# Rescheduling of the MoBA attention in a fused transformer layer: scores and values split, probabilities kept in a reused buffer, projection order changed

A Trainium2 kernel in Tile, reviewed for correctness before it was run.

## The reference

~~~python
import jax, jax.numpy as jnp
from jax import lax
import numpy as np
D_MODEL = 2048
BATCH = 1
SEQ = 256
DEPTH = 1
HEAD_DIM = 128
MLA_HEADS = D_MODEL // (2 * HEAD_DIM)
MOBA_HEADS = D_MODEL // (2 * HEAD_DIM)
MLA_NOPE = 128
MLA_ROPE = 64
MLA_V = 128
KV_RANK = 512
MOBA_BLOCK = 256
MOBA_TOPK = 3
Q_CHUNK = 128
MOBA_Q_CHUNK = 64
PLE_DIM = 256
ROPE_THETA = 10000.0
EPS = 1e-6
NEG = -1e30
D_FF = -(-8 * D_MODEL // (3 * 256)) * 256
MLA_Q_COLS = MLA_HEADS * (MLA_NOPE + MLA_ROPE)
MOBA_W = MOBA_HEADS * HEAD_DIM
MLA_OUT = MLA_HEADS * MLA_V
MIX_WIDTH = MLA_OUT + MOBA_W
IN_COLS = MLA_Q_COLS + KV_RANK + MLA_ROPE + 3 * MOBA_W
kernel_name = "hybrid_mla_moba_parallel_heads"
def rmsnorm(x, g):
    xf = x.astype(jnp.float32)
    y = xf * lax.rsqrt(jnp.mean(xf * xf, axis=-1, keepdims=True) + EPS)
    return (y * g.astype(jnp.float32)).astype(x.dtype)
def rope(x, pos):
    d = x.shape[-1]
    half = d // 2
    inv = ROPE_THETA ** (-(jnp.arange(half, dtype=jnp.float32) * 2.0 / d))
    ang = pos.astype(jnp.float32)[:, :, None, None] * inv
    cos, sin = jnp.cos(ang), jnp.sin(ang)
    x1 = x[..., :half].astype(jnp.float32)
    x2 = x[..., half:].astype(jnp.float32)
    return jnp.concatenate([x1 * cos - x2 * sin, x2 * cos + x1 * sin], axis=-1).astype(x.dtype)
def mla_attention(q_nope, q_pe, k_nope, k_pe, v):
    B, S, H, _ = q_nope.shape
    nc = S // Q_CHUNK
    scale = (MLA_NOPE + MLA_ROPE) ** -0.5
    def to_chunks(t):
        return t.reshape(B, nc, Q_CHUNK, H, t.shape[-1]).transpose(1, 0, 3, 2, 4)
    kn = k_nope.transpose(0, 2, 1, 3)
    vv = v.transpose(0, 2, 1, 3)
    key_idx = jnp.arange(S)
    def step(args):
        qn, qp, c = args
        s = (jnp.einsum('bhqd,bhkd->bhqk', qn, kn, preferred_element_type=jnp.float32)
             + jnp.einsum('bhqr,bkr->bhqk', qp, k_pe, preferred_element_type=jnp.float32)) * scale
        qpos = c * Q_CHUNK + jnp.arange(Q_CHUNK)
        s = jnp.where(key_idx[None, :] <= qpos[:, None], s, NEG)
        prob = jax.nn.softmax(s, axis=-1)
        return jnp.einsum('bhqk,bhkd->bhqd', prob.astype(vv.dtype), vv)
    out = lax.map(step, (to_chunks(q_nope), to_chunks(q_pe), jnp.arange(nc)))
    return out.transpose(1, 0, 3, 2, 4).reshape(B, S, H * MLA_V)
def moba_attention(q, k, v):
    B, S, H, dh = q.shape
    nb = -(-S // MOBA_BLOCK)
    pad = nb * MOBA_BLOCK - S
    scale = dh ** -0.5
    qh = q.transpose(0, 2, 1, 3)
    kp = jnp.pad(k.transpose(0, 2, 1, 3), ((0, 0), (0, 0), (0, pad), (0, 0)))
    vp = jnp.pad(v.transpose(0, 2, 1, 3), ((0, 0), (0, 0), (0, pad), (0, 0)))
    kb = kp.reshape(B, H, nb, MOBA_BLOCK, dh)
    vb = vp.reshape(B, H, nb, MOBA_BLOCK, dh)
    counts = jnp.clip(S - jnp.arange(nb) * MOBA_BLOCK, 1, MOBA_BLOCK).astype(jnp.float32)
    kmean = kb.astype(jnp.float32).sum(axis=3) / counts[:, None]
    gate = jnp.einsum('bhsd,bhnd->bhsn', qh.astype(jnp.float32), kmean)
    qblk = jnp.arange(S) // MOBA_BLOCK
    gate = jnp.where(jnp.arange(nb)[None, :] < qblk[:, None], gate, NEG)
    ksel = min(MOBA_TOPK, nb)
    _, idx = lax.top_k(gate, ksel)
    nc = S // MOBA_Q_CHUNK
    qc_all = qh.reshape(B, H, nc, MOBA_Q_CHUNK, dh).transpose(2, 0, 1, 3, 4)
    ic_all = idx.reshape(B, H, nc, MOBA_Q_CHUNK, ksel).transpose(2, 0, 1, 3, 4)
    bi = jnp.arange(B)[:, None, None, None]
    hi = jnp.arange(H)[None, :, None, None]
    def step(args):
        qc, ic, c = args
        qpos = c * MOBA_Q_CHUNK + jnp.arange(MOBA_Q_CHUNK)
        blk = (c * MOBA_Q_CHUNK) // MOBA_BLOCK
        k_sel = kb[bi, hi, ic]
        v_sel = vb[bi, hi, ic]
        s_sel = jnp.einsum('bhqd,bhqnjd->bhqnj', qc, k_sel, preferred_element_type=jnp.float32) * scale
        valid = jnp.arange(ksel)[None, :] < (qpos // MOBA_BLOCK)[:, None]
        s_sel = jnp.where(valid[:, :, None], s_sel, NEG).reshape(B, H, MOBA_Q_CHUNK, ksel * MOBA_BLOCK)
        k_own = lax.dynamic_slice_in_dim(kp, blk * MOBA_BLOCK, MOBA_BLOCK, axis=2)
        v_own = lax.dynamic_slice_in_dim(vp, blk * MOBA_BLOCK, MOBA_BLOCK, axis=2)
        s_own = jnp.einsum('bhqd,bhjd->bhqj', qc, k_own, preferred_element_type=jnp.float32) * scale
        own_pos = blk * MOBA_BLOCK + jnp.arange(MOBA_BLOCK)
        s_own = jnp.where(own_pos[None, :] <= qpos[:, None], s_own, NEG)
        prob = jax.nn.softmax(jnp.concatenate([s_sel, s_own], axis=-1), axis=-1)
        p_sel = prob[..., :ksel * MOBA_BLOCK].reshape(B, H, MOBA_Q_CHUNK, ksel, MOBA_BLOCK)
        p_own = prob[..., ksel * MOBA_BLOCK:]
        return (jnp.einsum('bhqnj,bhqnjd->bhqd', p_sel.astype(v_sel.dtype), v_sel)
                + jnp.einsum('bhqj,bhjd->bhqd', p_own.astype(v_own.dtype), v_own))
    out = lax.map(step, (qc_all, ic_all, jnp.arange(nc)))
    return out.transpose(1, 0, 3, 2, 4).reshape(B, S, H * dh)
def setup_inputs(seed: int = 0) -> dict:
    key = jax.random.key(seed)
    ks = jax.random.split(key, 20)
    f32 = jnp.float32
    def w(k, shape, fan_in):
        return jax.random.normal(k, shape, f32) * (fan_in ** -0.5)
    def gain(k, shape):
        return 1.0 + 0.02 * jax.random.normal(k, shape, f32)
    x = jax.random.normal(ks[0], (BATCH, SEQ, D_MODEL), f32)
    p = jax.random.normal(ks[1], (DEPTH, BATCH, SEQ, PLE_DIM), f32)
    positions = jnp.broadcast_to(jnp.arange(SEQ, dtype=jnp.int32)[None, :], (BATCH, SEQ))
    return {
        "x": x,
        "p": p,
        "positions": positions,
        "attn_norm": gain(ks[2], (DEPTH, D_MODEL)),
        "w_in": w(ks[3], (DEPTH, D_MODEL, IN_COLS), D_MODEL),
        "kv_norm": gain(ks[4], (DEPTH, KV_RANK)),
        "w_ukv": w(ks[5], (DEPTH, KV_RANK, MLA_HEADS * (MLA_NOPE + MLA_V)), KV_RANK),
        "w_o": w(ks[6], (DEPTH, MIX_WIDTH, D_MODEL), MIX_WIDTH),
        "ffn_norm": gain(ks[7], (DEPTH, D_MODEL)),
        "w_gate": w(ks[8], (DEPTH, D_MODEL, D_FF), D_MODEL),
        "w_up": w(ks[9], (DEPTH, D_MODEL, D_FF), D_MODEL),
        "w_down": w(ks[10], (DEPTH, D_FF, D_MODEL), D_FF),
        "ple_norm": gain(ks[11], (DEPTH, D_MODEL)),
        "w_ple_gate": w(ks[12], (DEPTH, D_MODEL, D_MODEL), D_MODEL),
        "w_ple_proj": w(ks[13], (DEPTH, PLE_DIM, D_MODEL), PLE_DIM),
        "final_norm": gain(ks[14], (D_MODEL,)),
    }
def reference(x, p, positions, attn_norm, w_in, kv_norm, w_ukv, w_o, ffn_norm,
              w_gate, w_up, w_down, ple_norm, w_ple_gate, w_ple_proj, final_norm):
    B, S, _ = x.shape
    splits = [MLA_Q_COLS, MLA_Q_COLS + KV_RANK, MLA_Q_COLS + KV_RANK + MLA_ROPE,
              MLA_Q_COLS + KV_RANK + MLA_ROPE + MOBA_W, MLA_Q_COLS + KV_RANK + MLA_ROPE + 2 * MOBA_W]
    h = x
    for i in range(DEPTH):
        a = rmsnorm(h, attn_norm[i])
        proj = a @ w_in[i]
        q_mla, c_kv, k_pe, q_mb, k_mb, v_mb = jnp.split(proj, splits, axis=-1)
        q_mla = q_mla.reshape(B, S, MLA_HEADS, MLA_NOPE + MLA_ROPE)
        q_nope, q_pe = q_mla[..., :MLA_NOPE], q_mla[..., MLA_NOPE:]
        q_pe = rope(q_pe, positions)
        k_pe = rope(k_pe[:, :, None, :], positions)[:, :, 0, :]
        kv = (rmsnorm(c_kv, kv_norm[i]) @ w_ukv[i]).reshape(B, S, MLA_HEADS, MLA_NOPE + MLA_V)
        k_nope, v_mla = kv[..., :MLA_NOPE], kv[..., MLA_NOPE:]
        out_mla = mla_attention(q_nope, q_pe, k_nope, k_pe, v_mla)
        q_mb = rope(q_mb.reshape(B, S, MOBA_HEADS, HEAD_DIM), positions)
        k_mb = rope(k_mb.reshape(B, S, MOBA_HEADS, HEAD_DIM), positions)
        v_mb = v_mb.reshape(B, S, MOBA_HEADS, HEAD_DIM)
        out_moba = moba_attention(q_mb, k_mb, v_mb)
        h = h + jnp.concatenate([out_mla, out_moba], axis=-1) @ w_o[i]
        f = rmsnorm(h, ffn_norm[i])
        h = h + (jax.nn.silu(f @ w_gate[i]) * (f @ w_up[i])) @ w_down[i]
        g = jax.nn.sigmoid(rmsnorm(h, ple_norm[i]) @ w_ple_gate[i])
        h = h + g * (p[i] @ w_ple_proj[i])
    return rmsnorm(h, final_norm)
_drawn_inputs = setup_inputs
def setup_inputs(seed=0):
    import zlib
    import numpy as np
    out = dict(_drawn_inputs(seed))
    spreads = {}
    factors = {'attn_norm': 8.0, 'kv_norm': 8.0, 'ffn_norm': 4.21, 'ple_norm': 8.0, 'final_norm': 2.786}
    for name, (base, spread) in spreads.items():
        noise = np.random.default_rng([zlib.crc32(name.encode()), seed]).standard_normal(out[name].shape)
        drawn = base * np.exp(spread * noise) if base else spread * noise
        out[name] = __import__('jax').numpy.asarray(drawn.astype(out[name].dtype))
    for name, factor in factors.items():
        out[name] = (out[name] * factor).astype(out[name].dtype)
    return out
~~~

## The kernel before

This version read memory that it had not written, or went out of bounds:

~~~text
RuntimeError: Attempt to read data for sbuf tensor oBh_2110 (id: 261) accessed memory that's potentially conflicting with
  - ckvT_515 (line 316, id: 78)
~~~

~~~python
from contextlib import ExitStack
import concourse.bass as bass
import concourse.tile as tile
from concourse import mybir
from concourse._compat import with_exitstack
F32 = mybir.dt.float32
F32R = mybir.dt.float32r
BF = mybir.dt.bfloat16
I32 = mybir.dt.int32
AF = mybir.ActivationFunctionType
ALU = mybir.AluOpType
AX = mybir.AxisListType
PSUM = bass.MemoryType.PSUM
SEQ, D = 256, 2048
NT = SEQ // 128
KD = D // 128
HM, HB = 8, 8
NOPE, ROPE, DH = 128, 64, 128
RANK, PLE, DFF = 512, 256, 5632
C_KV = HM * (NOPE + ROPE)
C_PE = C_KV + RANK
C_QB = C_PE + ROPE
C_KB = C_QB + HB * DH
C_VB = C_KB + HB * DH
EPS = 1e-6
NEG = -1e30
MAGIC = 12582912.0
TWO_PI = 6.283185307179586
@with_exitstack
def kernel_body(ctx, tc, x, p, positions, attn_norm, w_in, kv_norm, w_ukv, w_o, ffn_norm,
                             w_gate, w_up, w_down, ple_norm, w_ple_gate, w_ple_proj, final_norm,
                             inv_freq, out):
    nc = tc.nc
    ctx.enter_context(tc.manual_schedule())
    const = ctx.enter_context(tc.tile_pool(name="const", bufs=1))
    wpool = ctx.enter_context(tc.tile_pool(name="wpool", bufs=3))
    big = ctx.enter_context(tc.tile_pool(name="big", bufs=1))
    work = ctx.enter_context(tc.tile_pool(name="work", bufs=2))
    small = ctx.enter_context(tc.tile_pool(name="small", bufs=2))
    psa = ctx.enter_context(tc.tile_pool(name="psa", bufs=4, space=PSUM))
    pso = ctx.enter_context(tc.tile_pool(name="pso", bufs=4, space=PSUM))
    def obank():
        return pso.tile([128, 512], F32, name="o", tag="o")
    grow = const.tile([52, 128], F32, name="grow")
    for g, r0, n in ((attn_norm, 0, 16), (kv_norm, 16, 4), (ffn_norm, 20, 16), (ple_norm, 36, 16)):
        nc.scalar.dma_start(grow[r0:r0 + n], g.rearrange("o (k q) -> (o k) q", q=128))
    posr = const.tile([NT, 128], I32, name="posr")
    nc.scalar.dma_start(posr, positions.rearrange("o (t q) -> (o t) q", q=128))
    inv = const.tile([128, 64], F32, name="inv")
    nc.scalar.dma_start(inv, bass.AP(tensor=inv_freq.tensor, offset=inv_freq.offset, ap=[[0, 128], [1, 64]]))
    jp = const.tile([128, 128], I32, name="jp")
    nc.gpsimd.iota(jp, pattern=[[1, 128]], base=0, channel_multiplier=-1)
    ident = const.tile([128, 128], F32, name="ident")
    nc.vector.tensor_scalar(ident, jp, 0.0, None, op0=ALU.is_equal)
    mask = const.tile([128, 384], F32, name="mask")
    nc.vector.memset(mask[:, 128:256], 0.0)
    nc.vector.tensor_scalar(mask[:, 0:128], jp, 0.0, NEG, op0=ALU.is_gt, op1=ALU.mult)
    nc.vector.tensor_scalar(mask[:, 256:384], jp, 0.0, NEG, op0=ALU.is_gt, op1=ALU.mult)
    gb = obank()
    nc.tensor.transpose(gb[:, 0:52], grow, ident[:52, :52])
    gain = const.tile([128, 52], F32, name="gain")
    nc.vector.tensor_copy(gain, gb[:, 0:52])
    G_ATT, G_KV, G_FFN, G_PLE = 0, 16, 20, 36
    aT = [big.tile([128, KD, SEQ], F32R, name=f"aT{i}") for i in range(2)]
    xt = big.tile([128, NT, D], F32, name="x", tag="xh")
    x_v = x.rearrange("b (t q) d -> q (b t) d", q=128)
    def load_x(dst, j):
        nc.sync.dma_start(dst[:, :, j * 512:(j + 1) * 512], x_v[:, :, j * 512:(j + 1) * 512])
    def split_psum(hi, lo, ps, scale=None):
        if scale is None:
            nc.scalar.copy(hi, ps)
            nc.vector.tensor_tensor(lo, ps, hi.bitcast(F32), op=ALU.subtract)
        else:
            nc.scalar.mul(hi, ps, scale)
            nc.vector.scalar_tensor_tensor(lo, ps, scale, hi.bitcast(F32), op0=ALU.mult, op1=ALU.subtract)
    def act_transpose(src, k0, g0, dst, kd0=None):
        kd0 = k0 if kd0 is None else kd0
        b = obank()
        for i in range(2):
            for t in range(NT):
                nc.tensor.transpose(b[:, (2 * i + t) * 128:(2 * i + t + 1) * 128],
                                    src[:, t, (k0 + i) * 128:(k0 + i + 1) * 128], ident)
        for i in range(2):
            split_psum(dst[0][:, kd0 + i, :], dst[1][:, kd0 + i, :], b[:, i * 256:(i + 1) * 256],
                       gain[:, g0 + k0 + i:g0 + k0 + i + 1])
    def square_sum(src, acc):
        junk = work.tile([128, 512], BF, name="junk", tag="junk")
        nc.scalar.activation(junk, src, AF.Square, accum_out=acc)
    def make_rstd(ss, n, name):
        v = small.tile([128, NT], F32, name="rs_v", tag="rs_v")
        nc.vector.tensor_reduce(v, ss, axis=AX.X, op=ALU.add)
        nc.vector.tensor_scalar(v, v, 1.0 / n, EPS, op0=ALU.mult, op1=ALU.add)
        s = small.tile([128, NT], F32, name="rs_s", tag="rs_s")
        nc.scalar.activation(s, v, AF.Sqrt)
        y = small.tile([128, NT], F32, name="rs_y", tag="rs_y")
        nc.vector.reciprocal(y, s)
        e = small.tile([128, NT], F32, name="rs_e", tag="rs_e")
        nc.vector.tensor_tensor(e, y, y, op=ALU.mult)
        nc.vector.tensor_tensor(e, e, v, op=ALU.mult)
        nc.vector.tensor_scalar(e, e, -0.5, 1.5, op0=ALU.mult, op1=ALU.add)
        r = const.tile([128, NT], F32, name=name)
        nc.vector.tensor_tensor(r, y, e, op=ALU.mult)
        return r
    units = []
    class Unit:
        pass
    def group(name, srcs, ks, chunks, lhs, evac, pool=None, bank_order=None):
        pairs = [ks[i:i + 2] for i in range(0, len(ks), 2)]
        st = {"banks": None}
        for i, pr in enumerate(pairs):
            u = Unit()
            u.name, u.srcs, u.ks, u.chunks, u.lhs, u.st = name, srcs, pr, chunks, lhs, st
            u.first, u.last, u.evac, u.pool = i == 0, i == len(pairs) - 1, evac, pool
            u.order = bank_order or [(c, t) for c in range(len(chunks)) for t in range(NT)]
            u.idx = i
            units.append(u)
    raw, whi, wlo = {}, {}, {}
    def load(i):
        if i >= len(units):
            return
        u = units[i]
        n = sum(c1 - c0 for _, c0, c1 in u.srcs)
        r = wpool.tile([128, 2, n], F32, name="raw", tag="raw")
        o = 0
        for w, c0, c1 in u.srcs:
            k0 = u.ks[0]
            nc.sync.dma_start(r[:, :, o:o + c1 - c0],
                              w[k0 * 128:(k0 + 2) * 128, c0:c1].rearrange("(k q) c -> q k c", q=128))
            o += c1 - c0
        raw[i] = r
    def split(i):
        if i >= len(units):
            return
        n = sum(c1 - c0 for _, c0, c1 in units[i].srcs)
        r = raw.pop(i)
        whi[i] = wpool.tile([128, 2, n], F32R, name="whi", tag="whi")
        wlo[i] = wpool.tile([128, 2, n], F32R, name="wlo", tag="wlo")
        nc.scalar.copy(whi[i], r)
        nc.vector.tensor_tensor(wlo[i], r, whi[i].bitcast(F32), op=ALU.subtract)
    def product(i):
        u = units[i]
        if u.first:
            u.st["banks"] = {}
            for ct in u.order:
                u.st["banks"][ct] = psa.tile([128, 512], F32, name="acc", tag="acc") if u.pool is None else obank()
        h, l = whi.pop(i), wlo.pop(i)
        for c, t in u.order:
            c0, c1 = u.chunks[c]
            b = u.st["banks"][c, t][:, 0:c1 - c0]
            for kk, k in enumerate(u.ks):
                xh, xl = u.lhs(k, t)
                nc.tensor.matmul(b, xh, h[:, kk, c0:c1], start=u.first and kk == 0, stop=False)
                nc.tensor.matmul(b, xl, h[:, kk, c0:c1], start=False, stop=False)
                nc.tensor.matmul(b, xh, l[:, kk, c0:c1], start=False, stop=u.last and kk == 1)
            if u.last:
                u.evac(c, t, c0, c1, b)
    tasks = []
    def add(gen, wait=0):
        tasks.append([wait, gen])
    def step():
        for tk in list(tasks):
            if tk[0] > 0:
                tk[0] -= 1
                continue
            try:
                d = next(tk[1])
                tk[0] = (d or 1) - 1
            except StopIteration:
                tasks.remove(tk)
    def lhs_of(tiles):
        return lambda k, t: (tiles[0][:, k, t * 128:(t + 1) * 128], tiles[1][:, k, t * 128:(t + 1) * 128])
    cos = const.tile([128, NT, 64], F32, name="cos")
    sin = const.tile([128, NT, 64], F32, name="sin")
    def rotary_tables():
        posf = const.tile([NT, 128], F32, name="posf")
        nc.vector.tensor_copy(posf, posr)
        b = obank()
        nc.tensor.transpose(b[:, 0:NT], posf, ident[:NT, :NT])
        pos = const.tile([128, NT], F32, name="pos")
        nc.vector.tensor_copy(pos, b[:, 0:NT])
        scr = work.tile([128, 4, NT, 64], F32, name="ra", tag="ra", bufs=1)
        ang, n, nh, pr = (scr[:, i] for i in range(4))
        eng = nc.vector
        for t in range(NT):
            eng.tensor_scalar(ang[:, t], inv, pos[:, t:t + 1], None, op0=ALU.mult)
        eng.tensor_scalar(n, ang, 1.0 / TWO_PI, MAGIC, op0=ALU.mult, op1=ALU.add)
        eng.tensor_scalar(n, n, MAGIC, None, op0=ALU.subtract)
        eng.tensor_scalar(nh, n, 1.0 / 2048.0, MAGIC, op0=ALU.mult, op1=ALU.add)
        eng.tensor_scalar(nh, nh, MAGIC, 2048.0, op0=ALU.subtract, op1=ALU.mult)
        eng.tensor_tensor(n, n, nh, op=ALU.subtract)
        import numpy as np
        rest, parts = TWO_PI, []
        for _ in range(3):
            c = float(np.floor(rest / 2.0 ** (np.floor(np.log2(rest)) - 10)) * 2.0 ** (np.floor(np.log2(rest)) - 10))
            parts.append(c)
            rest -= c
        parts.append(float(np.float32(rest)))
        for c in parts:
            for m in (nh, n):
                eng.scalar_tensor_tensor(ang, m, -c, ang, op0=ALU.mult, op1=ALU.add)
        PI = 3.1415925
        eng.tensor_scalar(ang, ang, PI, -PI, op0=ALU.min, op1=ALU.max)
        nc.scalar.activation(sin, ang, AF.Sin)
        eng.tensor_scalar(pr, ang, -1.0, None, op0=ALU.mult)
        eng.tensor_tensor(pr, pr, ang, op=ALU.max)
        eng.tensor_scalar(pr, pr, -1.0, TWO_PI / 4.0, op0=ALU.mult, op1=ALU.add)
        nc.scalar.activation(cos, pr, AF.Sin)
    def rope(x1, x2, cs, sn, shape, o1=None, o2=None):
        n = 1
        for s in shape[1:]:
            n *= s
        names = "abc"[:len(shape) - 1]
        pat = f"q ({' '.join(names)}) -> q {' '.join(names)}"
        kw = {m: s for m, s in zip(names, shape[1:])}
        a = work.tile([128, 512], F32, name="ra", tag="ra", bufs=1)
        b = work.tile([128, 512], F32, name="rb", tag="rb", bufs=1)
        a, b = a[:, :n].rearrange(pat, **kw), b[:, :n].rearrange(pat, **kw)
        o1 = x1 if o1 is None else o1
        o2 = x2 if o2 is None else o2
        tt = nc.vector.tensor_tensor
        tt(a, x1, sn, op=ALU.mult)
        tt(b, x2, sn, op=ALU.mult)
        tt(o1, x1, cs, op=ALU.mult)
        tt(o1, o1, b, op=ALU.subtract)
        tt(o2, x2, cs, op=ALU.mult)
        tt(o2, o2, a, op=ALU.add)
    kpeT = const.tile([128, SEQ], F32, name="kpeT")
    def head(scale, qT, kT, v, oT, qpe=None):
        s = obank()
        for q, c0, nk in ((0, 0, 128), (1, 128, 256)):
            nc.tensor.matmul(s[:, c0:c0 + nk], qT[:, q * 128:(q + 1) * 128], kT[:, 0:nk],
                             start=True, stop=qpe is None)
            if qpe is not None:
                qp, r0 = qpe
                nc.tensor.matmul(s[:, c0:c0 + nk], qp[r0:r0 + 64, q * 128:(q + 1) * 128],
                                 kpeT[r0:r0 + 64, 0:nk], start=False, stop=True)
        P = work.tile([128, 384], F32, name="P", tag="P")
        nc.vector.scalar_tensor_tensor(P, s[:, 0:384], scale, mask, op0=ALU.mult, op1=ALU.add)
        nm = small.tile([128, 2], F32, name="nm", tag="nm")
        sm = small.tile([128, 2], F32, name="sm", tag="sm")
        cols = ((0, 128), (128, 384))
        for q, (c0, c1) in enumerate(cols):
            nc.vector.tensor_reduce(nm[:, q:q + 1], P[:, c0:c1], axis=AX.X, op=ALU.max, negate=True)
        for q, (c0, c1) in enumerate(cols):
            nc.scalar.activation(P[:, c0:c1], P[:, c0:c1], AF.Exp, bias=nm[:, q:q + 1],
                                 accum_out=sm[:, q:q + 1])
        ri = small.tile([128, 2], F32, name="ri", tag="ri")
        nc.vector.reciprocal(ri, sm)
        for q, (c0, c1) in enumerate(cols):
            nc.vector.tensor_scalar(P[:, c0:c1], P[:, c0:c1], ri[:, q:q + 1], None, op0=ALU.mult)
        yield 2
        b = obank()
        for i in range(3):
            nc.tensor.transpose(b[:, i * 128:(i + 1) * 128], P[:, i * 128:(i + 1) * 128], ident)
        pT = work.tile([128, 384], F32, name="pT", tag="pT")
        nc.scalar.copy(pT, b[:, 0:384])
        yield 1
        o = obank()
        nc.tensor.matmul(o[:, 0:256], v(0), pT[:, 0:256], start=True, stop=False)
        nc.tensor.matmul(o[:, 128:256], v(1), pT[:, 256:384], start=False, stop=True)
        split_psum(oT[0], oT[1], o[:, 0:256])
    def heads(gens):
        for g in gens:
            add(g)
            yield 1
    S = {}
    ssx = const.tile([128, NT, 4], F32, name="ssx")
    ssc = const.tile([128, NT, 1], F32, name="ssc")
    def x_piece(j):
        act_transpose(xt, 4 * j, G_ATT, aT)
        act_transpose(xt, 4 * j + 2, G_ATT, aT)
    def prologue():
        x_piece(0)
        yield 1
        rotary_tables()
        x_piece(1)
        for t in range(NT):
            square_sum(xt[:, t, 0:512], ssx[:, t, 0:1])
        yield 2
        x_piece(2)
        for t in range(NT):
            square_sum(xt[:, t, 512:1024], ssx[:, t, 1:2])
        yield 2
        x_piece(3)
        for j in (2, 3):
            for t in range(NT):
                square_sum(xt[:, t, j * 512:(j + 1) * 512], ssx[:, t, j:j + 1])
        yield 1
        S["rx"] = make_rstd(ssx, D, "rx")
    def stage_tile(n):
        return big.tile([128, NT, n], F32, name="stage", tag="stage")
    def evac_scaled(dst, rstd):
        def f(c, t, c0, c1, b):
            if "d" not in S or S["d"][0] is not dst:
                S["d"] = (dst, dst())
            nc.scalar.mul(S["d"][1][:, t, c0:c1], b, S[rstd][:, t:t + 1])
        return f
    def evac_group(key, alloc, rstd, after):
        left = {"n": None}
        def f(c, t, c0, c1, b):
            if left["n"] is None:
                left["n"] = len(S["nbanks"])
                S[key] = alloc()
            nc.scalar.mul(S[key][:, t, c0:c1], b, S[rstd][:, t:t + 1])
            left["n"] -= 1
            if left["n"] == 0:
                after()
        return f
    def cs_b(tab, t, nh, half):
        src = tab[:, t, ::(64 // half)] if half != 64 else tab[:, t, :]
        return src[:, None, :].to_broadcast([128, nh, half])
    def after_ga():
        def g():
            st = S["ga"]
            S["qpe"] = big.tile([128, 2, 1024], F32, name="qpe", tag="f1l")
            ckt = big.tile([128, 2, 4, SEQ], F32R, name="ckvT", tag="f1h")
            ck = [ckt[:, 0], ckt[:, 1]]
            S["ckvT"] = ck
            for t in range(NT):
                square_sum(st[:, t, 0:512], ssc[:, t, 0:1])
            kp = work.tile([128, NT, 2, 64], F32, name="kp", tag="kp", bufs=1)
            pe = st[:, :, 512:576]
            for i in range(2):
                rope(pe[:, :, 0:32], pe[:, :, 32:64], cos[:, :, ::2], sin[:, :, ::2], [128, NT, 32],
                     kp[:, :, i, 0:32], kp[:, :, i, 32:64])
            yield 1
            S["rc"] = make_rstd(ssc, RANK, "rc")
            act_transpose(st, 0, G_KV, ck)
            act_transpose(st, 2, G_KV, ck)
            yield 1
            b = obank()
            for t in range(NT):
                nc.tensor.transpose(b[:, t * 128:(t + 1) * 128], kp[:, t].rearrange("q a b -> q (a b)"), ident)
            nc.scalar.copy(kpeT, b[:, 0:256])
        add(g())
    def transpose_heads(src, col, n, dst):
        for i0 in range(0, n, 2):
            b = obank()
            for i in range(2):
                for t in range(NT):
                    nc.tensor.transpose(b[:, (2 * i + t) * 128:(2 * i + t + 1) * 128],
                                        src[:, t, col(i0 + i):col(i0 + i) + 128], ident)
            nc.scalar.copy(dst[:, i0:i0 + 2, :], b.rearrange("q (a s) -> q a s", a=2))
            yield 1
    def qk_tile():
        if "qk" not in S:
            S["qk"] = [big.tile([128, 8, SEQ], F32, name=f"qk{i}", tag=f"f2{'hl'[i]}") for i in range(2)]
        return S["qk"]
    def after_q_mla(half):
        def g():
            st = S["q"]
            qk = qk_tile()
            qp = S["qpe"][:, half, 0:512].rearrange("q (t h r) -> q t h r", t=NT, h=4)
            qpT = S["qpe"][:, half, 512:1024].rearrange("q (h s) -> q h s", h=2)
            S["qpT", half] = qpT
            s4 = st.rearrange("q t (h r) -> q t h r", h=4)
            for t in range(NT):
                rope(s4[:, t, :, 128:160], s4[:, t, :, 160:192], cs_b(cos, t, 4, 32), cs_b(sin, t, 4, 32),
                     [128, 4, 32], qp[:, t, :, 0:32], qp[:, t, :, 32:64])
            yield 1
            yield from transpose_heads(st, lambda i: i * 192, 4, qk[0][:, 4 * half:4 * half + 4])
            b = obank()
            for j in range(2):
                for t in range(NT):
                    nc.tensor.transpose(b[:, (2 * j + t) * 128:(2 * j + t + 1) * 128],
                                        qp[:, t, 2 * j:2 * j + 2, :].rearrange("q a b -> q (a b)"), ident)
            nc.scalar.copy(qpT, b.rearrange("q (h s) -> q h s", h=2))
        add(g())
    def after_kv(half):
        def g():
            st = S["kv", half]
            qk = S["qk"]
            yield 1
            yield from transpose_heads(st, lambda i: i * 256, 4, qk[1][:, 4 * half:4 * half + 4])
            yield 1
            gens = []
            for i in range(4):
                hh = 4 * half + i
                gens.append(head((NOPE + ROPE) ** -0.5, qk[0][:, hh], qk[1][:, hh],
                                 lambda kt, i=i: st[:, kt, i * 256 + 128:i * 256 + 256],
                                 (S["oM"][0][:, hh, :], S["oM"][1][:, hh, :]),
                                 (S["qpT", half][:, i // 2], 64 * (i % 2))))
            yield from heads(gens)
        add(g())
    def after_qk_moba(half):
        def g():
            st = S["qkb"]
            qk = S["qk"] if half == 0 else S["qk"]
            s8 = st.rearrange("q t (h r) -> q t h r", r=128)
            for t in range(NT):
                rope(s8[:, t, :, 0:64], s8[:, t, :, 64:128], cs_b(cos, t, 8, 64), cs_b(sin, t, 8, 64), [128, 8, 64])
                yield 1
            yield from transpose_heads(st, lambda i: i * 128, 4, qk[0][:, 4 * half:4 * half + 4])
            yield from transpose_heads(st, lambda i: 512 + i * 128, 4, qk[1][:, 4 * half:4 * half + 4])
            S["moba", half] = True
            if half == 1:
                yield from moba_heads(1)
        add(g())
    def parts_tile(name, slot):
        return [big.tile([128, 8, SEQ], F32R, name=name + s, tag=f"f{slot}{s}") for s in "hl"]
    def moba_heads(half):
        if "oB" not in S:
            S["oB"] = parts_tile("oB", 1)
        v = S["vb"]
        gens = []
        for i in range(4):
            hh = 4 * half + i
            gens.append(head(DH ** -0.5, S["qk"][0][:, hh], S["qk"][1][:, hh],
                             lambda kt, hh=hh: v[:, kt, hh * 128:(hh + 1) * 128],
                             (S["oB"][0][:, hh, :], S["oB"][1][:, hh, :])))
        yield from heads(gens)
    def after_v_moba():
        def g():
            yield 1
            yield from moba_heads(0)
        add(g())
    def simple_evac(key, alloc, rstd, after, nb=4):
        left = {"n": nb}
        def f(c, t, c0, c1, b):
            if left["n"] == nb:
                S[key] = alloc()
            nc.scalar.mul(S[key][:, t, c0:c1], b, S[rstd][:, t:t + 1])
            left["n"] -= 1
            if left["n"] == 0:
                after()
        return f
    wi, wu, wo = w_in[0], w_ukv[0], w_o[0]
    K16 = list(range(KD))
    C2 = [(0, 512), (512, 1024)]
    a_l = lhs_of(aT)
    def kv_alloc(half):
        if "uv" not in S:
            S["uv"] = big.tile([128, 2, NT, 1024], F32, name="uv", tag="xh")
        return S["uv"][:, half]
    def oM_alloc():
        S["oM"] = parts_tile("oM", 0)
    oM_alloc()
    def ck_l(k, t):
        return lhs_of(S["ckvT"])(k, t)
    group("ga", [(wi, C_KV, C_QB)], K16, [(0, 288), (288, 576)], a_l,
          simple_evac("ga", lambda: stage_tile(576), "rx", after_ga))
    group("q0", [(wi, 0, 768)], K16, [(0, 384), (384, 768)], a_l,
          simple_evac("q", lambda: stage_tile(768), "rx", lambda: after_q_mla(0)))
    group("u0", [(wu, 0, 1024)], [0, 1, 2, 3], C2, ck_l,
          simple_evac(("kv", 0), lambda: kv_alloc(0), "rc", lambda: after_kv(0)))
    group("q1", [(wi, 768, 1536)], K16, [(0, 384), (384, 768)], a_l,
          simple_evac("q", lambda: stage_tile(768), "rx", lambda: after_q_mla(1)))
    group("u1", [(wu, 1024, 2048)], [0, 1, 2, 3], C2, ck_l,
          simple_evac(("kv", 1), lambda: kv_alloc(1), "rc", lambda: after_kv(1)))
    group("qk0", [(wi, C_QB, C_QB + 512), (wi, C_KB, C_KB + 512)], K16, C2, a_l,
          simple_evac("qkb", lambda: stage_tile(1024), "rx", lambda: after_qk_moba(0)))
    group("v", [(wi, C_VB, C_VB + 1024)], K16, C2, a_l,
          simple_evac("vb", lambda: big.tile([128, NT, 1024], F32, name="vb", tag="vb"), "rx", after_v_moba))
    group("qk1", [(wi, C_QB + 512, C_KB), (wi, C_KB + 512, C_VB)], K16, C2, a_l,
          simple_evac("qkb", lambda: stage_tile(1024), "rx", lambda: after_qk_moba(1)))
    def o_l(k, t):
        tl = S["oM"] if k < 8 else S["oB"]
        return lhs_of(tl)(k % 8, t)
    ssh = const.tile([128, NT, 4], F32, name="ssh")
    ssp = const.tile([128, NT, 4], F32, name="ssp")
    ssf = const.tile([128, NT, 4], F32, name="ssf")
    def add_evac(col0, ss, after):
        left = {"n": 4}
        def f(c, t, c0, c1, b):
            h = S["h"]
            hs = h[:, t, col0 + c0:col0 + c1]
            nc.vector.tensor_tensor(hs, hs, b, op=ALU.add)
            if ss is not None:
                q = (col0 + c0) // 512
                square_sum(hs, ss[:, t, q:q + 1])
            left["n"] -= 1
            if left["n"] == 0 and after is not None:
                after()
        return f
    def norm_half(k0, g0, ss=None, name=None):
        def after():
            def g():
                for k in range(k0, k0 + 8, 2):
                    act_transpose(S["h"], k, g0, aT)
                    if k == k0 and ss is not None:
                        S[name] = make_rstd(ss, D, name)
                    if k % 4 == 2:
                        yield 1
            add(g())
        return after
    group("wo0", [(wo, 0, 1024)], K16, C2, o_l, add_evac(0, ssh, norm_half(0, G_FFN)))
    group("wo1", [(wo, 1024, 2048)], K16, C2, o_l, add_evac(1024, ssh, norm_half(8, G_FFN, ssh, "rf")))
    ffT = {}
    def gate_evac(ci, n, is_last):
        def f(c, t, c0, c1, b):
            if "ff" not in S:
                S["ff"] = stage_tile(1024)
            st = S["ff"][:, t, c0:c1]
            nc.scalar.activation(st, b, AF.Sigmoid, scale=S["rf"][:, t:t + 1])
            nc.vector.scalar_tensor_tensor(st, b, S["rf"][:, t:t + 1], st, op0=ALU.mult, op1=ALU.mult)
        return f
    def up_evac(ci, n, nb):
        left = {"n": nb}
        def f(c, t, c0, c1, b, off=0):
            st = S["ff"][:, t, c0 - off:c1 - off]
            nc.vector.scalar_tensor_tensor(st, b, S["rf"][:, t:t + 1], st, op0=ALU.mult, op1=ALU.mult)
            left["n"] -= 1
            if left["n"] == 0:
                add(ff_transpose(ci, n, S.pop("ff")))
        return f
    def ff_transpose(ci, n, st):
        tl = ffT[ci] = parts_tile("ffT", ci % 3)
        for k in range(0, n // 128, 2):
            b = obank()
            for i in range(2):
                for t in range(NT):
                    nc.tensor.transpose(b[:, (2 * i + t) * 128:(2 * i + t + 1) * 128],
                                        st[:, t, (k + i) * 128:(k + i + 1) * 128], ident)
            split_psum(tl[0][:, k:k + 2, :], tl[1][:, k:k + 2, :], b.rearrange("q (a s) -> q a s", a=2))
            if k % 4 == 2:
                yield 1
    def ff_l(k, t):
        ci, kk = divmod(k, 8)
        return lhs_of(ffT[ci])(kk, t)
    wg, wup, wd = w_gate[0], w_up[0], w_down[0]
    def ffn_chunk(ci):
        c0 = ci * 1024
        if c0 + 1024 <= DFF:
            group(f"g{ci}", [(wg, c0, c0 + 1024)], K16, C2, a_l, gate_evac(ci, 1024, False))
            group(f"u{ci}", [(wup, c0, c0 + 1024)], K16, C2, a_l, up_evac(ci, 1024, 4))
        else:
            ge, ue = gate_evac(ci, 512, True), up_evac(ci, 512, 2)
            def both(c, t, a0, a1, b):
                if c == 0:
                    ge(c, t, a0, a1, b)
                else:
                    ue(c, t, a0, a1, b, 512)
            group(f"gu{ci}", [(wg, c0, DFF), (wup, c0, DFF)], K16, C2, a_l, both)
    for ci in range(3):
        ffn_chunk(ci)
    for hc in range(2):
        group(f"da{hc}", [(wd, hc * 1024, hc * 1024 + 1024)], list(range(24)), C2, ff_l, add_evac(hc * 1024, None, None))
    for ci in range(3, 6):
        ffn_chunk(ci)
    for hc in range(2):
        group(f"db{hc}", [(wd, hc * 1024, hc * 1024 + 1024)], list(range(24, 44)), C2, ff_l,
              add_evac(hc * 1024, ssp, norm_half(8 * hc, G_PLE, ssp if hc else None, "rp")))
    def p_l(k, t):
        return lhs_of([ffT[5][0][:, 4:6], ffT[5][1][:, 4:6]])(k, t)
    p_v = p[0, 0].rearrange("(t q) e -> q t e", q=128)
    def p_load():
        st = work.tile([128, NT, PLE], F32, name="ra", tag="ra", bufs=1)
        nc.sync.dma_start(st, p_v)
        fg = big.tile([128, D], F32, name="fg", tag="vb")
        S["fg"] = fg
        nc.sync.dma_start(fg, bass.AP(tensor=final_norm.tensor, offset=final_norm.offset, ap=[[0, 128], [1, D]]))
        yield 3
        b = obank()
        for i in range(2):
            for t in range(NT):
                nc.tensor.transpose(b[:, (2 * i + t) * 128:(2 * i + t + 1) * 128],
                                    st[:, t, i * 128:(i + 1) * 128], ident)
        split_psum(ffT[5][0][:, 4:6], ffT[5][1][:, 4:6], b.rearrange("q (a s) -> q a s", a=2))
    wpg, wpp = w_ple_gate[0], w_ple_proj[0]
    PE_B = {}
    def pe_evac(hc):
        def f(c, t, c0, c1, b):
            PE_B[hc, c, t] = b
        return f
    def pg_evac(hc):
        def f(c, t, c0, c1, b):
            if "sg" not in S:
                S["sg"] = stage_tile(1024)
            st = S["sg"][:, t, c0:c1]
            col = hc * 1024 + c0
            hs = S["h"][:, t, col:col + 512]
            nc.scalar.activation(st, b, AF.Sigmoid, scale=S["rp"][:, t:t + 1])
            nc.vector.tensor_tensor(st, st, PE_B[hc, c, t], op=ALU.mult)
            nc.vector.tensor_tensor(hs, hs, st, op=ALU.add)
            square_sum(hs, ssf[:, t, col // 512:col // 512 + 1])
            if (c, t) == (1, 1):
                S.pop("sg")
        return f
    for hc in range(2):
        group(f"pg{hc}", [(wpg, hc * 1024, hc * 1024 + 1024)], K16, C2, a_l, pg_evac(hc))
        pos_pe = len(units) - 4
        group(f"pe{hc}", [(wpp, hc * 1024, hc * 1024 + 1024)], [0, 1], C2, p_l, pe_evac(hc), pool="o")
        units.insert(pos_pe, units.pop())
    def reload_x():
        S["h"] = big.tile([128, NT, D], F32, name="h", tag="xh")
        for j in range(4):
            load_x(S["h"], j)
        yield 1
    load_x(xt, 0)
    load(0)
    load(1)
    load_x(xt, 1)
    load(2)
    load_x(xt, 2)
    load_x(xt, 3)
    split(0)
    pro = prologue()
    next(pro)
    split(1)
    add(pro)
    for i, u in enumerate(units):
        load(i + 3)
        split(i + 2)
        if u.name == "qk1" and u.idx == 2:
            add(reload_x())
        if u.name == "db0" and u.idx == 4:
            add(p_load())
        step()
        product(i)
    rfin = make_rstd(ssf, D, "rfin")
    out_v = out.rearrange("b (t q) d -> q (b t) d", q=128)
    for t in range(NT):
        for c in range(2):
            sl = slice(c * 1024, (c + 1) * 1024)
            nc.vector.scalar_tensor_tensor(S["h"][:, t, sl], S["h"][:, t, sl], rfin[:, t:t + 1], S["fg"][:, sl],
                                           op0=ALU.mult, op1=ALU.mult)
            nc.sync.dma_start(out_v[:, t, sl], S["h"][:, t, sl])
_INS = ["x", "p", "positions", "attn_norm", "w_in", "kv_norm", "w_ukv", "w_o", "ffn_norm", "w_gate", "w_up",
        "w_down", "ple_norm", "w_ple_gate", "w_ple_proj", "final_norm"]
def kernel(**inputs):
    import numpy as np
    import concourse.bacc as bacc
    from concourse.bass_utils import run_bass_kernel_spmd
    nc = bacc.Bacc("TRN2", target_bir_lowering=False, num_devices=1)
    arrays, args = {}, []
    for name in _INS:
        a = np.ascontiguousarray(inputs[name])
        arrays[f"in_{name}"] = a
        args.append(nc.dram_tensor(f"in_{name}", a.shape, mybir.dt.from_np(a.dtype), kind="ExternalInput").ap())
    inv = (10000.0 ** (-(np.arange(64, dtype=np.float64) * 2.0 / 128.0))).astype(np.float32).reshape(1, 64)
    arrays["in_inv_freq"] = inv
    args.append(nc.dram_tensor("in_inv_freq", inv.shape, mybir.dt.from_np(inv.dtype), kind="ExternalInput").ap())
    o = nc.dram_tensor("out_h", (1, SEQ, D), F32, kind="ExternalOutput").ap()
    with tile.TileContext(nc) as tc:
        kernel_body(tc, *args, o)
    r = run_bass_kernel_spmd(nc, [arrays], core_ids=[0])
    return r.results[0]["out_h"]
~~~

## The change

The change makes every attention output ready before the output projection reads it. The projection order becomes q/k first half, q/k second half, then v. MoBA scores and softmax run while later projections stream, and the transposed probabilities of all eight heads stay in one tile that takes the `xh` slot after the MLA values. Once v is evacuated, the eight value products run two per step under the MLA half of `wo0`, and x is reloaded into the same slot for the residual. Counter `done` is there to hold back the qk overwrite and the MoBA heads until the MLA heads that they must follow have been emitted, and `doneB` to hold back each value product until its head's probabilities have been emitted.

~~~diff
--- before.py
+++ after.py
@@ -224,18 +224,18 @@
         tt(o1, o1, b, op=ALU.subtract)
         tt(o2, x2, cs, op=ALU.mult)
         tt(o2, o2, a, op=ALU.add)
     kpeT = const.tile([128, SEQ], F32, name="kpeT")
-    def head(scale, qT, kT, v, oT, qpe=None):
+    def scores(scale, qT, kT, qpe, pT):
         s = obank()
         for q, c0, nk in ((0, 0, 128), (1, 128, 256)):
             nc.tensor.matmul(s[:, c0:c0 + nk], qT[:, q * 128:(q + 1) * 128], kT[:, 0:nk],
                              start=True, stop=qpe is None)
             if qpe is not None:
                 qp, r0 = qpe
                 nc.tensor.matmul(s[:, c0:c0 + nk], qp[r0:r0 + 64, q * 128:(q + 1) * 128],
                                  kpeT[r0:r0 + 64, 0:nk], start=False, stop=True)
-        P = work.tile([128, 384], F32, name="P", tag="P")
+        P = work.tile([128, 384], F32, name="P", tag="P", bufs=3)
         nc.vector.scalar_tensor_tensor(P, s[:, 0:384], scale, mask, op0=ALU.mult, op1=ALU.add)
         nm = small.tile([128, 2], F32, name="nm", tag="nm")
         sm = small.tile([128, 2], F32, name="sm", tag="sm")
         cols = ((0, 128), (128, 384))
@@ -247,24 +247,39 @@
         ri = small.tile([128, 2], F32, name="ri", tag="ri")
         nc.vector.reciprocal(ri, sm)
         for q, (c0, c1) in enumerate(cols):
             nc.vector.tensor_scalar(P[:, c0:c1], P[:, c0:c1], ri[:, q:q + 1], None, op0=ALU.mult)
-        yield 2
+        yield 1
         b = obank()
         for i in range(3):
             nc.tensor.transpose(b[:, i * 128:(i + 1) * 128], P[:, i * 128:(i + 1) * 128], ident)
-        pT = work.tile([128, 384], F32, name="pT", tag="pT")
-        nc.scalar.copy(pT, b[:, 0:384])
-        yield 1
+        nc.scalar.copy(pT(), b[:, 0:384])
+    def values(v, pT, oT):
         o = obank()
         nc.tensor.matmul(o[:, 0:256], v(0), pT[:, 0:256], start=True, stop=False)
         nc.tensor.matmul(o[:, 128:256], v(1), pT[:, 256:384], start=False, stop=True)
         split_psum(oT[0], oT[1], o[:, 0:256])
-    def heads(gens):
-        for g in gens:
-            add(g)
-            yield 1
-    S = {}
+    def head_mla(half, i):
+        hh = 4 * half + i
+        st = S["kv", half]
+        t = []
+        def alloc():
+            t.append(work.tile([128, 384], F32, name="pT", tag="pT"))
+            return t[0]
+        yield from scores((NOPE + ROPE) ** -0.5, S["qk"][0][:, hh], S["qk"][1][:, hh],
+                          (S["qpT", half][:, i // 2], 64 * (i % 2)), alloc)
+        yield 1
+        values(lambda kt: st[:, kt, i * 256 + 128:i * 256 + 256], t[0],
+               (S["oM"][0][:, hh, :], S["oM"][1][:, hh, :]))
+        S["done"] += 1
+    def head_moba(hh):
+        def alloc():
+            if "pTb" not in S:
+                S["pTb"] = big.tile([128, 8, 384], F32, name="pTb", tag="xh")
+            return S["pTb"][:, hh]
+        yield from scores(DH ** -0.5, S["qk"][0][:, hh], S["qk"][1][:, hh], None, alloc)
+        S["doneB"] += 1
+    S = {"done": 0, "doneB": 0}
     ssx = const.tile([128, NT, 4], F32, name="ssx")
     ssc = const.tile([128, NT, 1], F32, name="ssc")
     def x_piece(j):
         act_transpose(xt, 4 * j, G_ATT, aT)
@@ -288,25 +303,8 @@
         yield 1
         S["rx"] = make_rstd(ssx, D, "rx")
     def stage_tile(n):
         return big.tile([128, NT, n], F32, name="stage", tag="stage")
-    def evac_scaled(dst, rstd):
-        def f(c, t, c0, c1, b):
-            if "d" not in S or S["d"][0] is not dst:
-                S["d"] = (dst, dst())
-            nc.scalar.mul(S["d"][1][:, t, c0:c1], b, S[rstd][:, t:t + 1])
-        return f
-    def evac_group(key, alloc, rstd, after):
-        left = {"n": None}
-        def f(c, t, c0, c1, b):
-            if left["n"] is None:
-                left["n"] = len(S["nbanks"])
-                S[key] = alloc()
-            nc.scalar.mul(S[key][:, t, c0:c1], b, S[rstd][:, t:t + 1])
-            left["n"] -= 1
-            if left["n"] == 0:
-                after()
-        return f
     def cs_b(tab, t, nh, half):
         src = tab[:, t, ::(64 // half)] if half != 64 else tab[:, t, :]
         return src[:, None, :].to_broadcast([128, nh, half])
     def after_ga():
@@ -372,48 +370,49 @@
             qk = S["qk"]
             yield 1
             yield from transpose_heads(st, lambda i: i * 256, 4, qk[1][:, 4 * half:4 * half + 4])
             yield 1
-            gens = []
             for i in range(4):
-                hh = 4 * half + i
-                gens.append(head((NOPE + ROPE) ** -0.5, qk[0][:, hh], qk[1][:, hh],
-                                 lambda kt, i=i: st[:, kt, i * 256 + 128:i * 256 + 256],
-                                 (S["oM"][0][:, hh, :], S["oM"][1][:, hh, :]),
-                                 (S["qpT", half][:, i // 2], 64 * (i % 2))))
-            yield from heads(gens)
+                add(head_mla(half, i))
+                yield 1
         add(g())
     def after_qk_moba(half):
         def g():
             st = S["qkb"]
-            qk = S["qk"] if half == 0 else S["qk"]
+            qk = S["qk"]
             s8 = st.rearrange("q t (h r) -> q t h r", r=128)
             for t in range(NT):
                 rope(s8[:, t, :, 0:64], s8[:, t, :, 64:128], cs_b(cos, t, 8, 64), cs_b(sin, t, 8, 64), [128, 8, 64])
+            yield 1
+            while S["done"] < 4 + 4 * half:
                 yield 1
-            yield from transpose_heads(st, lambda i: i * 128, 4, qk[0][:, 4 * half:4 * half + 4])
-            yield from transpose_heads(st, lambda i: 512 + i * 128, 4, qk[1][:, 4 * half:4 * half + 4])
-            S["moba", half] = True
-            if half == 1:
-                yield from moba_heads(1)
+            q = transpose_heads(st, lambda i: i * 128, 4, qk[0][:, 4 * half:4 * half + 4])
+            k = transpose_heads(st, lambda i: 512 + i * 128, 4, qk[1][:, 4 * half:4 * half + 4])
+            for _ in zip(q, k):
+                yield 1
+            while S["done"] < 8:
+                yield 1
+            for i in range(4):
+                add(head_moba(4 * half + i))
+                if i == 1:
+                    yield 1
         add(g())
     def parts_tile(name, slot):
         return [big.tile([128, 8, SEQ], F32R, name=name + s, tag=f"f{slot}{s}") for s in "hl"]
-    def moba_heads(half):
-        if "oB" not in S:
-            S["oB"] = parts_tile("oB", 1)
-        v = S["vb"]
-        gens = []
-        for i in range(4):
-            hh = 4 * half + i
-            gens.append(head(DH ** -0.5, S["qk"][0][:, hh], S["qk"][1][:, hh],
-                             lambda kt, hh=hh: v[:, kt, hh * 128:(hh + 1) * 128],
-                             (S["oB"][0][:, hh, :], S["oB"][1][:, hh, :])))
-        yield from heads(gens)
     def after_v_moba():
         def g():
-            yield 1
-            yield from moba_heads(0)
+            S["oB"] = parts_tile("oB", 1)
+            v = S["vb"]
+            for hh in range(8):
+                while S["doneB"] <= hh:
+                    yield 1
+                values(lambda kt: v[:, kt, hh * 128:(hh + 1) * 128], S["pTb"][:, hh],
+                       (S["oB"][0][:, hh, :], S["oB"][1][:, hh, :]))
+                if hh % 2 == 1:
+                    yield 1
+            S["h"] = big.tile([128, NT, D], F32, name="h", tag="xh")
+            for j in range(4):
+                load_x(S["h"], j)
         add(g())
     def simple_evac(key, alloc, rstd, after, nb=4):
         left = {"n": nb}
         def f(c, t, c0, c1, b):
@@ -448,12 +447,12 @@
     group("u1", [(wu, 1024, 2048)], [0, 1, 2, 3], C2, ck_l,
           simple_evac(("kv", 1), lambda: kv_alloc(1), "rc", lambda: after_kv(1)))
     group("qk0", [(wi, C_QB, C_QB + 512), (wi, C_KB, C_KB + 512)], K16, C2, a_l,
           simple_evac("qkb", lambda: stage_tile(1024), "rx", lambda: after_qk_moba(0)))
+    group("qk1", [(wi, C_QB + 512, C_KB), (wi, C_KB + 512, C_VB)], K16, C2, a_l,
+          simple_evac("qkb", lambda: stage_tile(1024), "rx", lambda: after_qk_moba(1)))
     group("v", [(wi, C_VB, C_VB + 1024)], K16, C2, a_l,
           simple_evac("vb", lambda: big.tile([128, NT, 1024], F32, name="vb", tag="vb"), "rx", after_v_moba))
-    group("qk1", [(wi, C_QB + 512, C_KB), (wi, C_KB + 512, C_VB)], K16, C2, a_l,
-          simple_evac("qkb", lambda: stage_tile(1024), "rx", lambda: after_qk_moba(1)))
     def o_l(k, t):
         tl = S["oM"] if k < 8 else S["oB"]
         return lhs_of(tl)(k % 8, t)
     ssh = const.tile([128, NT, 4], F32, name="ssh")
@@ -580,13 +579,8 @@
         group(f"pg{hc}", [(wpg, hc * 1024, hc * 1024 + 1024)], K16, C2, a_l, pg_evac(hc))
         pos_pe = len(units) - 4
         group(f"pe{hc}", [(wpp, hc * 1024, hc * 1024 + 1024)], [0, 1], C2, p_l, pe_evac(hc), pool="o")
         units.insert(pos_pe, units.pop())
-    def reload_x():
-        S["h"] = big.tile([128, NT, D], F32, name="h", tag="xh")
-        for j in range(4):
-            load_x(S["h"], j)
-        yield 1
     load_x(xt, 0)
     load(0)
     load(1)
     load_x(xt, 1)
@@ -600,10 +594,8 @@
     add(pro)
     for i, u in enumerate(units):
         load(i + 3)
         split(i + 2)
-        if u.name == "qk1" and u.idx == 2:
-            add(reload_x())
         if u.name == "db0" and u.idx == 4:
             add(p_load())
         step()
         product(i)
~~~

## The check

The check is the build for the chip, then a run in the instruction-level simulator with its race detector on. The run must end, and the outputs must be finite and agree with the reference within bounds. The ways it can end:

A. it passes
B. a data race: two accesses to the same memory (SBUF, PSUM or DRAM) that nothing orders, a PSUM bank conflict among them
C. a semaphore race: a wait that different increments can meet, or an increment or clear that is not ordered with a wait and can change what the wait sees
D. deadlock or hang: instructions wait on each other for ever, whether the build finds the cycle, the simulator stops, or the run times out
E. NaN or inf turns up in an output or on the way
F. wrong values: finite, but they differ from the reference by more than the check allows
G. a read of memory that was never written or still holds another tile's data, or an access out of bounds
H. the build refuses the kernel: no space, an operand or instruction that the hardware rules do not allow, or a check of the builder such as low-precision accumulation
I. the chip stops the program with an error

## The review, before the run

Emission order decides everything here: `step()` advances each task once per unit, then `product(i)` is emitted. The unit numbers are ga 0-7, q0 8-15, u0 16-17, q1 18-25, u1 26-27, qk0 28-35, qk1 36-43, v 44-51, wo0 52-59, wo1 60-67.

**oB, the tile in the earlier error.** v is evacuated in product 51, so `after_v_moba` first runs at step 52. It emits heads 0-1, 2-3, 4-5 and 6-7 at steps 52 to 55. `o_l` reads `S["oB"]` from k=8, which is product 56. All eight heads are written by then. The loop `while S["doneB"] <= hh` never waits, because doneB is 8 at step 50. The f1 slots are free: `ckvT` is last read in product 27 and `qpe` by the scores of MLA head 7 at step 36.

**MLA heads.** `after_kv(0)` adds heads at steps 22-25, and `done` reaches 4 at step 28. `after_kv(1)` adds heads at 32-35, and the values of heads 4 to 7 come at 35-38, so `done` is 8 at step 38. `qpT` is complete at steps 19 and 29, before the scores at 23 and 33.

**qk reuse.** MoBA half 0 overwrites `qk[...][:, 0:4]` at steps 37-38, with MLA heads 0-3 finished at 28. MLA heads 4-7 use the other columns. Half 1 overwrites `[:, 4:8]` at 45-46, after `done` is 8. `zip(q, k)` ends on the exhausted q with k suspended after its last transpose, so no transpose is lost.

**xh slot (x, uv, pTb, h).** x is last read at step 4 and uv is first written in product 17. uv is last read at step 38 and `pTb` first written at step 41, behind `while S["done"] < 8`. pTb is last read at step 55 and h loaded at 56. `add_evac` needs h in product 59. Each new owner follows the old owner's readers, so a slot wait points backwards and forms no cycle.

**stage.** The first-half qkb is last read at step 38 and replaced in product 43. The second half is last read at 46, and the next use is product 75.

**P, pT and PSUM.** P lives from one step to the next; finishing heads precede new ones in the task list, and three slots cover it. pT has one producer and one consumer a step apart, with values emitted before the next head's copy. The 4+4 PSUM tiles fill the eight banks. Other `obank` tiles are drained promptly; the `pe` units hold four until the `pg` evacuation, when no task requests one.

**Space.** const is about 7.0 KB, wpool 73,728, big 114,688, work 14,848 and small 448 bytes, in all about 210,700 bytes per partition. The SBUF page of the Trainium skill gives about 208 KiB usable, or 212,992. The third P slot fits with roughly 2.3 KB left. This is a narrow margin.

**Code after wo0, which the earlier error leaves unproven.** aT is rewritten at 60-61 and 68-69, before products 68 and 72 read the respective halves. ffT chunks 0, 1 and 2 take f0, f1 and f2 after oM, oB and qk are dead. Chunks 3-5 follow da1. The p columns `ffT[5][...][:, 4:6]` are written at step 187 and read at unit 204. `rf` and `rp` exist before their evacuations.

**Accumulation.** In `values`, the first matmul starts columns 0:256 and the second adds columns 128:256 with `start=False`, on bits that the first set. In `scores`, the second start comes after the first region is complete. This fits the PSUM page's rule that a start clears bits, not data.

**Maths.** With S=256 and one MoBA block, no selected block is valid, so causal own-block attention is correct. The mask, scale, head columns, duplicated `kpeT` rows and deferred rstd agree with the reference. NEG gives exp 0. Weights and projection activations use hi/lo F32R splits; attention uses F32. The large gains make softmax sharp, so numerics deserve the least trust: the LUT functions, `accum_out`, and an `inv_freq` rounded from float64.

Chances: A 0.80, B 0.03, C 0.01, D 0.03, E 0.01, F 0.06, G 0.03, H 0.03, I 0.00.

Forecast: A

## The result

The version passed the check.

## Why

**The oB tile.** The earlier run stopped on a read of `oBh_2110` over bytes that belonged to `ckvT_515`. Both tiles use tag `f1h`, so the read reached part of oB that had no write before it in code order.

The old order fits this. qk1 filled units 44-51, so its task started at step 52. Two rope steps (52-53) and four transpose steps (54-57) put head 4 in the task list at step 58. Its scores came at step 59, its transposes at 61 and its values at 62. `wo0` filled units 52-59, and product 58 reads k=12, which is head 4.

In the new order v is the last of the input projections, in units 44-51. Of the attention, only the value products remain after it. `if hh % 2 == 1:` lets two heads through per step, so heads 0-7 are emitted at steps 52-55. Product 56 is the first to read `S["oB"]`, and `step()` precedes `product(i)`.

**The pTb tile.** Computing scores before v requires the probabilities to be stored. `big.tile([128, 8, 384], F32, name="pTb", tag="xh")` takes 12,288 bytes per partition in a slot already sized at 16,384, so `big` does not grow. MLA values last read uv at step 38. MoBA heads 0-1 are added at step 39, scored at step 40 and copied into pTb at step 41.

**The h tile.** The last value product reads pTb at step 55, and `S["h"]` is allocated and loaded at step 56. The first `h = S["h"]` in `add_evac` is in product 59. With one head per step, the oB reads would still follow their writes by this count. h, however, would be allocated only at step 60, and product 59 would raise a KeyError during the build (not run).

**The qk tiles.** MoBA half 0 overwrites columns 0-3 at steps 37-38, and MLA heads 0-3 finish at step 28. Half 1 overwrites columns 4-7 at steps 45-46, and MLA heads 4-7 finish at step 38. `zip(q, k)` abandons k only after its second and last transpose pair.

**The counters.** By the step count no `done` or `doneB` loop ever waits. `done` is 8 at step 38 and first tested against 8 at step 39. `doneB` is 8 at step 50 and first tested at step 52. The unit order does the ordering here; the loops would matter if a group became shorter or moved.

**Space and numbers.** The hand total is 210,688 bytes per partition, with `P` at three slots, and the build accepted it. With one block `valid` is false everywhere, so causal attention over the own block is the whole MoBA result, and the check confirmed the values.

**Not settled.** The unit order, the split head, the storage of the probabilities and the reload of x all changed together, and no run isolates one. By count two slots for `P` would also do, since older heads read theirs before newer heads write; that was not run. The earlier error names the tile but not the product that read it; the link to product 58 is a count by hand.

## On a chip

A simulator pass does not show the error on a chip: the ScalarE page of the Trainium skill gives measured `exp` errors of up to 165 ULP for inputs in [1,2) and describes table-based evaluation, and this kernel uses Exp, Sin, Sqrt and Sigmoid with sharp softmax inputs. Nothing shown says how closely the simulator models those tables or F32R matmuls, and no chip run is shown.

## The review in hindsight

The forecast was right. The deciding step was to turn the generator schedule into unit numbers and compare first reader with last writer: "It emits heads 0-1, 2-3, 4-5 and 6-7 at steps 52 to 55. `o_l` reads `S["oB"]` from k=8, which is product 56." That closed the place where the earlier run had stopped. The same count was carried through `xh`, qk, stage and the FFN slots, where the new order could have moved the fault.

The byte total was also worked out rather than assumed, which mattered with roughly 2.3 KB left.

One wording is loose. The review says `pTb` is first written "behind `while S["done"] < 8`", as if the loop did the ordering. By its own numbers `done` is already 8 at step 38, and by the count the test comes at step 39, so the loop never holds anything back. The review says this of `doneB` but not of `done`. The conclusion is unaffected.

## What to carry to other kernels

Where tasks are emitted by generators between units of a main stream, number the units and steps. For each part of a tile, check that the write it needs is emitted before its first read, since a read emitted first can find the previous owner's bytes, as the earlier run did. When a fix moves work earlier by storing an intermediate in a reused slot, repeat the count for the slot's old and next owners and check the tile's bytes against the slot. Check too whether a guard loop ever waits: if it does not, the safety lies in the order of the units, and moving a group calls for a new count.
